# A change to a kernel

A Trainium2 kernel in raw Bass. Each change is traced through the code before it is run; then its result is given, and at the end why.

## The inputs

From the reference program:

~~~python
D_MODEL = 1024
BATCH = 1
SEQ = 512
DEPTH = 1
DEC_BATCH = 1
DEC_SEQ = 64
PAST_LEN = 512
CHUNK = 64
HEAD_DIM = 64
SWA_HEADS = 8
SWA_KV_HEADS = 2
SWA_GROUP = SWA_HEADS // SWA_KV_HEADS
WINDOW = 128
WINDOW_CHUNKS = WINDOW // CHUNK
SB_HEADS = 8
SB_BLOCK = 128
N_BUCKETS = 32
MAX_DISTANCE = 128
D_FF = 4 * D_MODEL
EPS = 1e-6
NEG_INF = -1e30
SWA_Q = SWA_HEADS * HEAD_DIM
SWA_KV = SWA_KV_HEADS * HEAD_DIM
SB_W = SB_HEADS * HEAD_DIM
D_IN = SWA_Q + 2 * SWA_KV + 3 * SB_W + 2 * D_MODEL
SPLITS = (SWA_Q, SWA_Q + SWA_KV, SWA_Q + 2 * SWA_KV, SWA_Q + 2 * SWA_KV + SB_W,
          SWA_Q + 2 * SWA_KV + 2 * SB_W, SWA_Q + 2 * SWA_KV + 3 * SB_W)
kernel_name = "streaming_swa_sink_stickbreak_hybrid_step"
_drawn_inputs = setup_inputs
def setup_inputs(seed: int = 0) -> dict:
    key = jax.random.key(seed)
    ks = jax.random.split(key, 20)
    f = jnp.float32
    def nrm(k, shape, scale):
        return jax.random.normal(k, shape, f) * scale
    swa_cache = min(WINDOW, PAST_LEN)
    return {
        "x_prompt": nrm(ks[0], (BATCH, SEQ, D_MODEL), 1.0),
        "x_sample": nrm(ks[1], (DEC_BATCH, DEC_SEQ, D_MODEL), 1.0),
        "cache_swa_k": nrm(ks[2], (DEPTH, DEC_BATCH, swa_cache, SWA_KV_HEADS, HEAD_DIM), 1.0),
        "cache_swa_v": nrm(ks[3], (DEPTH, DEC_BATCH, swa_cache, SWA_KV_HEADS, HEAD_DIM), 1.0),
        "cache_sb_k": nrm(ks[4], (DEPTH, DEC_BATCH, PAST_LEN, SB_HEADS, HEAD_DIM), 1.0),
        "cache_sb_v": nrm(ks[5], (DEPTH, DEC_BATCH, PAST_LEN, SB_HEADS, HEAD_DIM), 1.0),
        "rel_bias_table": nrm(ks[6], (N_BUCKETS, SWA_HEADS), 0.1),
        "g_norm1": 1.0 + nrm(ks[7], (DEPTH, D_MODEL), 0.05),
        "w_in": nrm(ks[8], (DEPTH, D_MODEL, D_IN), D_MODEL ** -0.5),
        "swa_sinks": nrm(ks[9], (DEPTH, SWA_HEADS), 0.5),
        "w_proj_a": nrm(ks[10], (DEPTH, SWA_Q, D_MODEL), SWA_Q ** -0.5),
        "w_proj_b": nrm(ks[11], (DEPTH, SB_W, D_MODEL), SB_W ** -0.5),
        "w_out": nrm(ks[12], (DEPTH, D_MODEL, D_MODEL), D_MODEL ** -0.5),
        "g_norm2": 1.0 + nrm(ks[13], (DEPTH, D_MODEL), 0.05),
        "w_up": nrm(ks[14], (DEPTH, D_MODEL, D_FF), D_MODEL ** -0.5),
        "w_down": nrm(ks[15], (DEPTH, D_FF, D_MODEL), D_FF ** -0.5),
        "g_final": 1.0 + nrm(ks[16], (D_MODEL,), 0.05),
    }
def setup_inputs(seed=0):
    import zlib
    import numpy as np
    out = dict(_drawn_inputs(seed))
    spreads = {}
    factors = {'cache_sb_k': 2.857, 'rel_bias_table': 8.0, 'swa_sinks': 8.0}
    for name, (base, spread) in spreads.items():
        noise = np.random.default_rng([zlib.crc32(name.encode()), seed]).standard_normal(out[name].shape)
        drawn = base * np.exp(spread * noise) if base else spread * noise
        out[name] = __import__('jax').numpy.asarray(drawn.astype(out[name].dtype))
    for name, factor in factors.items():
        out[name] = (out[name] * factor).astype(out[name].dtype)
    return out
~~~

## The kernel

This version passes the check below. Parts that the changes do not touch are left out, as marked.

~~~python
from contextlib import ExitStack
import numpy as np
import concourse.bass as bass
from concourse import mybir
F32 = mybir.dt.float32
F32R = mybir.dt.float32r
BF16 = mybir.dt.bfloat16
I32 = mybir.dt.int32
ALU = mybir.AluOpType
ACT = mybir.ActivationFunctionType
P = 128
D = 1024
KT = D // P
SEQ, NEW = 512, 64
TOK = SEQ + NEW
# ... lines 16 to 27 left out
NB, RELS = 32, 384
# ... lines 29 to 32 left out
def build(nc, x_prompt, x_sample, cache_swa_k, cache_swa_v, cache_sb_k, cache_sb_v, rel_table, g1, w_in, sinks,
          w_pa, w_pb, w_out, g2, w_up, w_down, gf, consts, onehot, y_prompt, y_sample, p_swa_k, p_swa_v,
          p_sb_k, p_sb_v, s_swa_k, s_swa_v, s_sb_k, s_sb_v):
    with ExitStack() as ctx:
        def sem(name):
            return ctx.enter_context(nc.semaphore(name))
# ... lines 39 to 51 left out
        a_hi = keep("a_hi", [P, KT, TOK], F32R)
        top[0] += 32
        a_lo = keep("a_lo", [P, KT, TOK], F32R)
# ... lines 55 to 58 left out
        ident = keep("ident", [P, P])
# ... lines 60 to 63 left out
        smask = keep("smask", [P, 4 * NEW], BF16)
        gcol = keep("gcol", [P, 2 * KT])
        qscale = keep("qscale", [P, QKV])
        nsink = keep("nsink", [P, SWH])
        ones1 = keep("ones1", [P, 1])
        ss = keep("ss", [P, 8])
        rtok = keep("rtok", [P, 8])
        corr = keep("corr", [P, 8])
        negm = keep("negm", [P, 2, 2])
        snk = keep("snk", [P, 2, 2])
        den = keep("den", [P, 2, 2])
        rden = keep("rden", [P, 2, 2])
        wk = -(-top[0] // 64) * 64
        def work(name, shape, off, dt=F32):
            return at(name, shape, dt, wk + off)
        qkvT = work("qkvT", [P, QKV, TOK], 0)
        sp_hi = work("sp_hi", [P, SBW], 32288, F32R)
        sp_lo = work("sp_lo", [P, SBW], 37920, F32R)
        oa_hi = work("oa_hi", [P, 4, TOK], 43584, F32R)
        oa_lo = work("oa_lo", [P, 4, TOK], 52832, F32R)
        gate = work("gate", [P, KT, TOK], 43584)
        m_a = work("m_a", [P, KT, TOK], 62080)
        ob_hi = work("ob_hi", [P, 4, TOK], 80512, F32R)
        ob_lo = work("ob_lo", [P, 4, TOK], 89760, F32R)
        sp = work("sp", [P, SBW], 8192)
        obt = work("obt", [P, SEQ], 98976)
        cV = work("cV", [P, 4, 512], 0)
        k_st = [at("k_st0", [P, SEQ], F32R, xoff + 10240), at("k_st1", [P, SEQ], F32R, xoff + 12288)]
        q_hi = [at("q_hi0", [P, SEQ], F32R, xoff + 14336), work("q_hi1", [P, SEQ], 0, F32R)]
        q_lo = [at("q_lo0", [P, SEQ], F32R, xoff + 16384), work("q_lo1", [P, SEQ], 2048, F32R)]
        v_st = work("v_st", [P, TT, 2, 2, HD], 4096, F32R)
        vR = at("vR", [P, TT + 1, 512], F32, xoff)
        cKT = at("cKT", [P, 4, PAST], F32, xoff + 10240)
        qa_st = at("qa_st", [P, 2, 4, TOK], F32R, xoff)
        kR = work("kR", [P, TT + 1, 512], 80512)
        ckR = work("ckR", [P, 4, 512], 90784)
        bias = work("bias", [P, SWH, 2 * P], 62080)
        s_sw = work("s_sw", [P, 2, 2, 2 * P], 70272)
        pT_hi = work("pT_hi", [P, 2, 4, P], 74368, F32R)
        pT_lo = work("pT_lo", [P, 2, 4, P], 34592, F32R)
        ka_hi = work("ka_hi", [P, KVH, KEYS], 80512, F32R)
        ka_lo = work("ka_lo", [P, KVH, KEYS], 86144, F32R)
        va_st = work("va_st", [P, 6, KVH, 2, HD], 91808, F32R)
        vaR = work("vaR", [P, 3, P], 97952)
        kaR = work("kaR", [P, 2, P], 99488)
        ckaR = work("ckaR", [P, P], 100512)
        frow = work("frow", [SWH, RELS], 95136)
        oneh = work("oneh", [NB, RELS], 97184)
        table = work("table", [NB, SWH], 99232)
        x_rows = work("x_rows", [P, TT + 1, D], 62080)
        junk = work("junk", [P, D], 82560)
# ... lines 115 to 121 stand in the diff
        F_hi = at("F_hi", [P, 7, 4, HALF], F32R, aoff)
        F_lo = work("F_lo", [P, 7, 4, HALF], 36896, F32R)
        up_t = work("up_t", [P, 2, TOK], 69248)
        up_f = work("up_f", [P, 2, TOK], 73856)
        T_f = work("T_f", [P, 4, HALF], 78464)
        S_f = work("S_f", [P, 4, 4, P], 83072)
        sq = work("sq", [P, 2, TOK], 83072)
        gf_b = work("gf_b", [P, D], 91296)
        rrep2 = work("rrep2", [P, TT + 1, P], 95392)
        sq_sum = work("sq_sum", [P, TOK], 97952)
        x_out = work("x_out", [P, TT + 1, D], 0)
        sq2 = work("sq2", [P, 2, TOK], 20512)
        pan = ctx.enter_context(nc.psum_tensor("pan", [P, 2, 2, 512], F32))
        att = ctx.enter_context(nc.psum_tensor("att", [P, 4, 512], F32))
        x_spill = nc.dram_tensor("x_spill", [P, KT, TOK], F32, kind="Internal").ap()
        rel_rows = nc.dram_tensor("rel_rows", [SWH, RELS], F32, kind="Internal").ap()
        toep = nc.dram_tensor("toep", [P, SWH, RELS], F32, kind="Internal").ap()
        raw_in = [sem("raw_in0"), sem("raw_in1")]
        w_hi_ready, w_lo_ready = sem("w_hi_ready"), sem("w_lo_ready")
        tile_out = sem("tile_out")
        tile_taken = sem("tile_taken")
        x_in, xs_in = [sem("x_in%d" % q) for q in range(4)], sem("xs_in")
        w_first = [sem("w_first0"), sem("w_first1")]
        xa_ready = sem("xa_ready")
# ... lines 146 to 151 stand in the diff
        ss_ready, ss_out, mean_ready, root_ready, rtok_ready = sem("ss_ready"), sem("ss_out"), sem("mean_ready"), sem("root_ready"), sem("rtok_ready")
        rrep_ready, rms_out, rms_ready = sem("rrep_ready"), sem("rms_out"), sem("rms_ready")
        spilled = sem("spilled")
        frow_out, frow_ready, rows_out, toep_out, bias_in = sem("frow_out"), sem("frow_ready"), sem("rows_out"), sem("toep_out"), sem("bias_in")
        ca_in = sem("ca_in")
        va_out, va_hi = sem("va_out"), sem("va_hi")
        sw_staged, sc_out, max_ready = sem("sw_staged"), sem("sc_out"), sem("max_ready")
        exp_ready, den_ready, rden_ready = sem("exp_ready"), sem("den_ready"), sem("rden_ready")
        qa_ready, bias_ready = sem("qa_ready"), sem("bias_ready")
        qa_hi_ready, ka_hi_ready, pT_split = sem("qa_hi_ready"), sem("ka_hi_ready"), sem("pT_split")
        p_ready, pT_out, pT_ready, swo_out, swo_hi, swo_taken = sem("p_ready"), sem("pT_out"), sem("pT_ready"), sem("swo_out"), sem("swo_hi"), sem("swo_taken")
        krows_out, vrows_out, vrows_ready, krows_ready = sem("krows_out"), sem("vrows_out"), sem("vrows_ready"), sem("krows_ready")
        csb_in, ckT_out, ckT_ready = sem("csb_in"), sem("ckT_out"), sem("ckT_ready")
        z_out, nabs_ready, e_ready, l_ready = sem("z_out"), sem("nabs_ready"), sem("e_ready"), sem("l_ready")
        sp_ready, sp_hi_ready, sp_split, tail_out, a_ready = sem("sp_ready"), sem("sp_hi_ready"), sem("sp_split"), sem("tail_out"), sem("a_ready")
        sbo_out, sbo_hi, sbo_taken = sem("sbo_out"), sem("sbo_hi"), sem("sbo_taken")
        kq_hi_ready, kq_ready, v_hi_ready, v_ready = sem("kq_hi_ready"), sem("kq_ready"), sem("v_hi_ready"), sem("v_ready")
        sp_added = sem("sp_added")
        a_hi_ready, a_split, ob_low, obt_ready = sem("a_hi_ready"), sem("a_split"), sem("ob_low"), sem("obt_ready")
        gate_ready, ma_gated = sem("gate_ready"), sem("ma_gated")
        mf_ready, m_hi_ready, m_ready = sem("mf_ready"), sem("m_hi_ready"), sem("m_ready")
        x_back = sem("x_back")
        sq_ready, sq_added, h2_hi_ready, h2_ready = sem("sq_ready"), sem("sq_added"), sem("h2_hi_ready"), sem("h2_ready")
        uf_ready, u_hi_ready = sem("uf_ready"), sem("u_hi_ready")
        t_part, t_ready, t_hi_ready, forms_ready = sem("t_part"), sem("t_ready"), sem("t_hi_ready"), sem("forms_ready")
        sum_ready, d_hi, pair_lo, s_lo = sem("sum_ready"), sem("d_hi"), sem("pair_lo"), sem("s_lo")
        quarter_lo = sem("quarter_lo")
        prod_out, taken = sem("prod_out"), sem("taken")
        xo_out, xo_ready, gf_in, y_ready_v, y_ready_a = sem("xo_out"), sem("xo_ready"), sem("gf_in"), sem("y_ready_v"), sem("y_ready_a")
        zero_ready, newton = sem("zero_ready"), sem("newton")
        stored = sem("stored")
        def sw_cols(t):
            return slice(0, WIN + NEW) if t == TT else slice(P, 2 * P) if t == 0 else slice(0, 2 * P)
        def sw_first(t):
            return 2 * P - WIN - NEW if t == TT else 0
        def sample_pT(kb, kn):
            return att[0:kn, 2, kb * 256:kb * 256 + 256].rearrange("p (e n) -> p e n", e=2)[:, :, 0:NEW]
        def proj_tile(n):
            return 4 * (n // 4) + 2 * (n % 2) + (n // 2) % 2
        def halves(ap):
            return ap.rearrange("p (h t) -> p h t", h=2)
        def pan_out(buf):
            return pan[:, buf, :, 0:HALF]
        def att_wide(pair):
            return att[:, 2 * pair:2 * pair + 2, :].rearrange("p b n -> p (b n)")[:, 0:TOK]
        ACT_X = (1, 3)
        DVE_X = tuple(k for k in range(KT) if k not in ACT_X)
        def x_bank(k):
            return att[:, k % 3, :]
        def landed(slot, count):
            return count - 32 if slot == 0 else count
# ... lines 203 to 215 left out
        V_BANKS = (att[:, 3], pan[:, 1, 0], pan[:, 1, 1], att[:, 3], att[:, 3])
# ... lines 217 to 236 left out
        def _(sp_):
# ... lines 238 to 248 left out
            def x_piece(q):
                cols = slice(q * 2 * P, (q + 1) * 2 * P)
                sp_.dma_start(x_rows[:, 0:TT, cols], x_prompt.rearrange("(t p) d -> p t d", p=P)[:, :, cols]).then_inc(x_in[q], 16)
# ... lines 252 to 271 left out
            sp_.wait_ge(frow_ready, 1)
# ... lines 273 to 275 left out
            sp_.dma_start(toep, rel_rows.unsqueeze(0).to_broadcast([P, SWH, RELS])).then_inc(toep_out, 16)
# ... lines 277 to 279 left out
            sp_.dma_start(bias[:], bass.AP(toep.tensor, P - 1, [[SWH * RELS - 1, P], [RELS, SWH], [1, 2 * P]])).then_inc(bias_in, 16)
# ... lines 281 to 375 left out
                own, other = slice(q * HD, (q + 1) * HD), slice((1 - q) * HD, (2 - q) * HD)
                nc.gpsimd.tensor_tensor(q_lo[q][own], qkvT[own, i + QB, 0:SEQ], q_hi[q][own].bitcast(F32), ALU.subtract)
                nc.gpsimd.tensor_tensor(k_st[q][other], qkvT[own, i + KB, 0:SEQ], k_st[q][own].bitcast(F32), ALU.subtract)
                nc.gpsimd.tensor_tensor(q_lo[q][other], qkvT[own, i + QB, 0:SEQ], q_hi[q][own].bitcast(F32), ALU.subtract).then_inc(kq_ready, 1)
                pool.wait_ge(kq_ready, i * 2 + (q + 1))
            with pool.Fori(0, 5) as b:
                split_body(b, range(4))
            split_body(5, (0, 1, 2))
            stage_low(0, 0, w_lo_ready, first_panel(5) + 3)
            split_body(5, (3,))
            stage_low(0, 1, w_lo_ready, first_panel(5) + 4)
            def unit_splits(b, stage=True):
                for q in range(2):
                    if q:
                        pool.wait_ge(a_split, b * 6 - 30)
                    split_body(b, (2 * q, 2 * q + 1))
                    if stage:
                        stage_low(b - 5, q, w_lo_ready, first_panel(b) + 2 * q + 2)
            unit_splits(6)
            with pool.Fori(7, 9) as b:
                unit_splits(b)
            unit_splits(9, stage=False)
            with pool.Fori(10, 12) as b:
                for j in range(4):
                    split(slot4(j), 1 - j // 2, j % 2, first_panel(b) + j + 1)
            def up_splits(c):
                for n in range(8):
                    split(slot4(n % 4), 1 - n // 2 % 2, n % 2, up_panel(c, n) + 1)
            def quarter_splits(c, p):
                rs = 1 - p % 2
                pool.wait_ge(d_hi, c * 20 + (5 * p + 1))
                for half in (slice(0, 4), slice(4, KT)):
                    nc.gpsimd.tensor_tensor(w_lo[:, 2, half, :], raw[:, rs, half, 0:P], w_hi[:, 2, half, :].bitcast(F32), ALU.subtract).then_inc(pair_lo, 1)
                pool.wait_ge(d_hi, c * 20 + (5 * p + 3))
                nc.gpsimd.tensor_tensor(w_lo[:, 0, 0:4, :], raw[:, rs, 4:8, P:2 * P], w_hi[:, 0, 0:4, :].bitcast(F32), ALU.subtract).then_inc(pair_lo, 1)
            with pool.Fori(0, 3) as c:
                up_splits(c)
                quarter_splits(c, 0)
            up_splits(3)
            for p in range(4):
                quarter_splits(3, p)
        @block.scalar
        def _(act):
            def round_w(panel, j, loads):
                act.wait_ge(raw_in[1 - j // 2], landed(1 - j // 2, loads * 32))
                act.wait_ge(tile_out, 2 * panel - 6)
                nc.scalar.activation(w_hi[:, slot4(j), :, :], raw[:, 1 - j // 2, :, (j % 2) * P:(j % 2 + 1) * P],
                                     ACT.Copy).then_inc(w_hi_ready, 1)
            def round_at(n):
                act.wait_ge(raw_in[n // 2 % 2], landed(n // 2 % 2, (n // 4 + 1) * 32))
                act.wait_ge(tile_out, 2 * n - 6)
# ... lines 427 to 435 stand in the diff
            def squares(n, t):
                w = width(t)
                if n == 0:
                    act.wait_ge(xs_in, 16)
                elif n == 1:
                    for q in range(4):
                        act.wait_ge(x_in[q], 16)
                if n:
                    act.wait_ge(ss_ready, n)
                nc.scalar.activation(junk[0:w, :], x_rows[0:w, t, :], ACT.Square, accum_out=ss[0:w, t:t + 1]).then_inc(ss_ready, 1)
            def round_first(h):
                act.wait_ge(w_first[h], 16)
                nc.scalar.activation(w_hi[:, 0:2, 4 * h:4 * h + 4, :], raw[:, 0, 4 * h:4 * h + 4, :].rearrange("p k (j n) -> p j k n", j=2),
                                     ACT.Copy).then_inc(w_hi_ready, 1)
            for k in range(KT):
                act.wait_ge(xT_out, k + 1)
                nc.scalar.activation(a_hi[:, k, 0:SEQ], x_bank(k), ACT.Copy, scale=gcol[:, k:k + 1]).then_inc(h_hi_ready, 1)
                if k in ACT_X:
                    nc.scalar.activation(xT[:, k, 0:SEQ], x_bank(k), ACT.Copy).then_inc(xa_ready, 1)
                if k == 0:
                    act.wait_ge(xs_scaled, 1)
                    nc.scalar.activation(a_hi[:, :, SEQ:TOK], xs_g[:], ACT.Copy).then_inc(xs_hi, 1)
                    round_first(0)
                elif k == 4:
                    nc.scalar.activation(xT[:, :, SEQ:TOK], att[:, 3, :].rearrange("p (k n) -> p k n", k=KT), ACT.Copy).then_inc(xs_ready, 1)
                elif k == 2:
                    round_first(1)
            squares(0, TT)
            act.wait_ge(frow_out, 1)
            nc.scalar.activation(frow[:], att[0:SWH, 3, 0:RELS], ACT.Copy).then_inc(frow_ready, 1)
            act.wait_ge(raw_in[1], 32)
            nc.scalar.activation(w_hi[:, 2, :, :], raw[:, 1, :, 0:P], ACT.Copy).then_inc(w_hi_ready, 1)
            for t in range(TT):
                squares(t + 1, t)
            act.wait_ge(mean_ready, 1)
            nc.scalar.activation(rtok[:, 0:TT + 1], ss[:, 0:TT + 1], ACT.Sqrt).then_inc(root_ready, 1)
            nc.scalar.activation(w_hi[:, 3, :, :], raw[:, 1, :, P:2 * P], ACT.Copy).then_inc(w_hi_ready, 1)
            act.preload_act_table_set("natural_log_exp_and_others")
            def qa_high(f):
                act.wait_ge(tile_taken, 2 * (2 + f) + 2)
                for e in range(2):
                    own = slice(e * HD, (e + 1) * HD)
                    last = nc.scalar.activation(qa_st[own, e, f, :], qkvT[own, QA + f, :], ACT.Copy)
                last.then_inc(qa_hi_ready, 1)
            round_at(4)
            act.wait_ge(tile_taken, 2)
            for e in range(KVH):
                own = slice(e * HD, (e + 1) * HD)
                for half in (slice(0, HD), slice(HD, P)):
                    nc.scalar.activation(ka_hi[half, e, 0:SEQ], qkvT[own, KA, 0:SEQ], ACT.Copy)
                    last = nc.scalar.activation(ka_hi[half, e, SEQ + WIN:], qkvT[own, KA, SEQ:TOK], ACT.Copy)
# ... lines 487 to 625 left out
            for n in range(KT):
                act.wait_ge(mf_ready, n + 1)
                nc.scalar.activation(a_hi[:, proj_tile(n), :], mg[:, n % 2, 1, :], ACT.Copy).then_inc(m_hi_ready, 1)
                if n % 2:
                    round_next(9, n // 2)
            for n in range(KT):
                act.wait_ge(tile_taken, 2 * (first_panel(10) + n) + 2)
                nc.scalar.activation(h_hi[:, n, :], xT[:, n, :], ACT.Copy, scale=gcol[:, KT + n:KT + n + 1]).then_inc(h2_hi_ready, 1)
# ... lines 634 to 642 left out
            def pair_high(c, p, step):
# ... lines 644 to 647 left out
                elif step == 1:
                    act.wait_ge(sum_ready, c * 16 + (4 * p + 2))
                    nc.scalar.activation(w_hi[:, 3, :, :], S_f[:, 0:2, :, :].rearrange("p s j n -> p (s j) n"), ACT.Copy).then_inc(d_hi, 1)
                elif step == 2:
# ... lines 652 to 674 left out
                for step, done in enumerate((2, 4, 6, 7)):
                    act.wait_ge(prod_out, c * 28 + (7 * p + done))
                    if p < 3:
                        pair_high(c, p + 1, step)
                    else:
                        round_up(c + 1, step)
            act.preload_act_table(ACT.Sqrt)
            for n in range(8):
                up_tile(0, n, norm=n == 0)
            with act.Fori(0, 3) as c:
                for p in range(4):
                    down_pair(c, p)
                for n in range(8):
                    up_tile(c + 1, n)
            act.preload_act_table(ACT.Sqrt)
            def square(b, tile, cols, taken_by, added):
                act.wait_ge(taken, TAKEN0 + taken_by)
                if added:
                    act.wait_ge(sq_added, added)
                nc.scalar.activation(sq2[:, b, cols], xT[:, tile, cols], ACT.Square).then_inc(sq_ready, 1)
            for p in range(3):
                if p:
                    for b in range(2):
                        square(b, 2 * p - 2 + b, slice(0, TOK), 7 * (12 + p) - 1 + b, 11 + 2 * p - 4 + b + 1 if p > 1 else None)
                down_pair(3, p)
            for b in range(2):
                square(b, 4 + b, slice(0, TOK), 7 * 15 - 1 + b, 14 + b)
            square(0, 6, EARLY, 7 * 15 + 4, 16)
            square(1, 7, EARLY, 7 * 15 + 5, 17)
            square(1, 7, LATE, 7 * 15 + 6, None)
            root(3, slice(0, 2))
            def scale(t, cols):
                return nc.scalar.activation(x_out[:, t, cols], x_out[:, t, cols], ACT.Copy, scale=rtok[:, t:t + 1])
            act.wait_ge(rtok_ready, 3)
            act.wait_ge(xo_ready, 10)
            scale(0, slice(0, D // 2))
            square(0, 6, LATE, 7 * 15 + 7, None)
            scale(0, slice(D // 2, D)).then_inc(y_ready_a, 1)
            root(4, slice(2, TT + 1))
            act.wait_ge(rtok_ready, 4)
            act.wait_ge(xo_ready, 12)
            scale(3, slice(0, D)).then_inc(y_ready_a, 1)
            act.wait_ge(y_ready_a, 2)
            act.dma_start(y_prompt[3 * P:4 * P, :], x_out[:, 3, :]).then_inc(stored, 16)
        @block.vector
        def _(dve):
            nc.vector.memset(mask2[:], 0.0).then_inc(warm_ready, 1)
            nc.vector.memset(ss[:], 1.0).then_inc(zero_ready, 1)
            nc.vector.memset(ones1[:], 1.0).then_inc(taken, TAKEN0)
            for first, last_, value in ((0, 4, SCALE), (4, 6, 1.0), (6, 10, SCALE), (10, QKV, 1.0)):
                nc.vector.memset(qscale[:, first:last_], value)
# ... lines 726 to 731 stand in the diff
                nc.vector.memset(mask2[:, 0:P], NEG)
                nc.vector.tensor_copy(mask2[:, P:2 * P], cst[:, P:2 * P])
                for h in range(4):
                    nc.vector.tensor_copy(smask[:, h * NEW:(h + 1) * NEW], cst[:, 2 * P:2 * P + NEW])
                nc.vector.tensor_scalar(nsink[:], nsink[:], -1.0, None, ALU.mult).then_inc(consts_ready, 1)
# ... lines 737 to 755 stand in the diff
                take_x(k)
            def token_rms(n, spread=True, cols=slice(0, TT + 1)):
                dve.wait_ge(root_ready, n)
                nc.vector.reciprocal(rtok[:, cols], rtok[:, cols]).then_inc(newton, 1)
                dve.wait_ge(newton, 3 * n - 2)
                nc.vector.scalar_tensor_tensor(out=corr[:, cols], in0=rtok[:, cols], scalar=-0.5, in1=rtok[:, cols],
                                               op0=ALU.mult, op1=ALU.mult).then_inc(newton, 1)
                dve.wait_ge(newton, 3 * n - 1)
                nc.vector.tensor_tensor(corr[:, cols], corr[:, cols], ss[:, cols], ALU.mult).then_inc(newton, 1)
                dve.wait_ge(newton, 3 * n)
                nc.vector.scalar_tensor_tensor(out=rtok[:, cols], in0=corr[:, cols], scalar=1.5, in1=rtok[:, cols],
                                               op0=ALU.add, op1=ALU.mult).then_inc(rtok_ready, 1)
                dve.wait_ge(rtok_ready, n)
                if spread:
                    out = (rrep, rrep2)[n - 1]
                    nc.vector.tensor_copy(out[:], rtok[:, 0:TT + 1].unsqueeze(2).to_broadcast([P, TT + 1, P])).then_inc(rrep_ready, 1)
                    dve.wait_ge(rms_out, n)
                    nc.vector.tensor_copy(rms[:], att_wide(0)).then_inc(rms_ready, 1)
                    dve.wait_ge(rms_ready, n)
            constants()
            dve.wait_ge(ss_ready, TT + 1)
            nc.vector.tensor_scalar(ss[:, 0:TT + 1], ss[:, 0:TT + 1], 1.0 / D, EPS, ALU.mult, ALU.add).then_inc(mean_ready, 1)
            token_rms(1)
            def take_qkv(panel, tile, buf, bank=None):
                dve.wait_ge(tile_out, 2 * panel + 2)
                nc.vector.scalar_tensor_tensor(out=halves(qkvT[:, tile, :]), in0=pan_out(buf) if bank is None else bank, scalar=qscale_of(tile),
                                               in1=halves(rms[:]), op0=ALU.mult, op1=ALU.mult).then_inc(tile_taken, 2)
            def qscale_of(tile):
                return qscale[:, bass.ds(tile, 1)] if not isinstance(tile, int) else qscale[:, tile:tile + 1]
            def qa_low(f):
                dve.wait_ge(qa_hi_ready, f + 1)
                for e in range(2):
                    own, other = slice(e * HD, (e + 1) * HD), slice((1 - e) * HD, (2 - e) * HD)
                    last = nc.vector.tensor_tensor(qa_st[other, e, f, :], qkvT[own, QA + f, :], qa_st[own, e, f, :].bitcast(F32), ALU.subtract)
                last.then_inc(qa_ready, 1)
            take_qkv(0, KA, 0)
            take_qkv(1, VA, 1)
            take_qkv(2, QA, 0, att[:, 2:4, 0:HALF])
            dve.wait_ge(consts_ready, 1)
            dve.wait_ge(ka_hi_ready, 1)
            for n in range(KVH):
                own = slice(n * HD, (n + 1) * HD)
                for half in (slice(0, HD), slice(HD, P)):
                    nc.vector.tensor_tensor(ka_lo[half, n, 0:SEQ], qkvT[own, KA, 0:SEQ], ka_hi[own, n, 0:SEQ].bitcast(F32), ALU.subtract)
                    nc.vector.tensor_tensor(ka_lo[half, n, SEQ + WIN:], qkvT[own, KA, SEQ:TOK], ka_hi[own, n, SEQ + WIN:].bitcast(F32), ALU.subtract)
            dve.wait_ge(rows_out, 16)
            dve.wait_ge(va_out, 1)
            new_v, cache_k, prompt_v = att[0:NEW, 1, 0:P], att[:, 1, 3 * P:4 * P], att[:, 0, :]
            for n in range(KVH):
                for half in (slice(0, HD), slice(HD, P)):
# ... lines 806 to 979 left out
            for i in range(4):
                for q in range(2):
# ... lines 982 to 1007 left out
                    elif q and i in (1, 2):
                        gate_m(4 * i - 4)
            take_ob(3, 1)
            def m_low(n):
                dve.wait_ge(m_hi_ready, n + 1)
                nc.vector.tensor_tensor(a_lo[:, proj_tile(n), :], mg[:, n % 2, 1, :], a_hi[:, proj_tile(n), :].bitcast(F32),
# ... lines 1014 to 1026 left out
            for n in range(KT):
# ... lines 1028 to 1030 left out
                nc.vector.scalar_tensor_tensor(out=h_lo[:, n, :], in0=xT[:, n, :], scalar=gcol[:, KT + n:KT + n + 1],
# ... lines 1032 to 1100 left out
            def up_phase(c):
                for n in range(8):
# ... lines 1103 to 1108 left out
                    elif n == 5:
                        low_12(c, 0)
                    elif n == 6:
# ... lines 1112 to 1118 left out
            def take_1(c, p):
                take(c, p, 1, 2 * p, low, pan[:, p % 2, 0, 0:HALF])
            def down_pair(c, p, rows_1=None, rows_2=None, samples=None, adds=None):
                bank_a, bank_c = pan[:, p % 2, 0, 0:HALF], pan[:, p % 2, 1, 0:HALF]
# ... lines 1123 to 1204 left out
            last_a, last_c = pan[:, 1, 0, 0:HALF], pan[:, 1, 1, 0:HALF]
# ... lines 1206 to 1242 left out
            nc.vector.tensor_tensor(x_out[0:NEW, TT, 6 * P:D], pan[0:NEW, 0, 0, 0:2 * P], gf_b[0:NEW, 6 * P:D], ALU.mult).then_inc(xo_ready, 1)
            token_rms(4, spread=False, cols=slice(2, TT + 1))
            dve.wait_ge(xo_ready, 12)
            for t in (2, 4):
                scale_rows(t)
        @block.tensor
        def _(pe):
            def mm3(out, wh, wl, xh, xl, first, last):
                for n, (w, x) in enumerate(((wh, xh), (wh, xl), (wl, xh))):
                    for h in range(2):
                        got = nc.tensor.matmul(out[:, h, 0:HALF], w, x[:, h * HALF:(h + 1) * HALF],
                                               start=first and n == 0, stop=last and n == 2)
                return got
            def panel(number, slot, buf, hi, lo, ks=range(KT), part=(0, KT), ready=None, taken=True, out=None):
                if part[0] == 0:
                    pe.wait_ge(w_lo_ready, number + 1)
                    if taken:
                        pe.wait_ge(tile_taken, 2 * number - 2)
                for n in range(*part):
                    k = ks[n]
                    if ready:
                        pe.wait_ge(ready[0], ready[1] + n + 1)
                    got = mm3(pan[:, buf, :, :] if out is None else out, w_hi[:, slot, k, :], w_lo[:, slot, k, :], hi[:, k, :], lo[:, k, :], n == 0, n == KT - 1)
                if part[1] == KT:
                    got.then_inc(tile_out, 2)
            def half_panel(number, c2, slot, hi, lo, last=None, middle=None):
                if c2 == 0:
                    pe.wait_ge(w_lo_ready, number + 1)
                pe.wait_ge(tile_taken, 2 * number - 1 + c2)
                for k in range(4):
                    if middle and k == 2:
                        middle()
                    if last and k == 3:
                        pe.wait_ge(*last)
                    got = mm3(pan[:, c2, :, :], w_hi[:, slot, 4 * c2 + k, :], w_lo[:, slot, 4 * c2 + k, :], hi[:, k, :], lo[:, k, :], k == 0, k == 3)
                got.then_inc(tile_out, 1)
            pe.wait_ge(warm_ready, 1)
            def on_zeros(n):
                for _ in range(n):
                    nc.tensor.matmul(pan[:, 0, 0, 0:2 * P], mask2[:, 0:P], mask2[:], start=True, stop=True)
            on_zeros(24)
            def x_out_tile(k):
                if k - 3 in ACT_X:
                    pe.wait_ge(h_ready, k - 2)
                elif k >= 3:
                    pe.wait_ge(xT_ready, DVE_X.index(k - 3) + 1)
                for t in range(TT):
                    got = nc.tensor.transpose(x_bank(k)[:, t * P:(t + 1) * P], x_rows[:, t, k * P:(k + 1) * P], ident[:])
                got.then_inc(xT_out, 1)
            def first_step(k):
                pe.wait_ge(h_ready, k + 1)
                for j in range(2):
                    for x in (a_hi, a_lo):
# ... lines 1296 to 1320 stand in the diff
                elif k == KT - 2:
# ... lines 1322 to 1327 stand in the diff
                    for h in range(2):
                        got = nc.tensor.matmul(pan[:, j, h, 0:HALF], w_lo[:, j, k, :], a_hi[:, k, h * HALF:(h + 1) * HALF], start=False, stop=k == KT - 1)
                got.then_inc(tile_out, 2)
            def spread_rms(n, rep):
                pe.wait_ge(rrep_ready, n)
                for t in range(TT + 1):
                    w = width(t)
                    got = nc.tensor.matmul(att_wide(0)[:, t * P:t * P + w], rep[0:w, t, :], ident[0:w, 0:w], start=True, stop=True)
# ... lines 1336 to 1341 stand in the diff
            pe.wait_ge(tile_taken, 4)
            pe.wait_ge(rms_ready, 1)
            pe.wait_ge(ca_in, 32)
            for t in range(TT):
                nc.tensor.transpose(att[:, 0, t * P:(t + 1) * P], qkvT[:, VA, t * P:(t + 1) * P], ident[:])
            nc.tensor.transpose(att[0:NEW, 1, 0:P], qkvT[:, VA, SEQ:TOK], ident[:])
            nc.tensor.transpose(att[:, 1, P:2 * P], qkvT[:, KA, SEQ - P:SEQ], ident[:])
            nc.tensor.transpose(att[0:NEW, 1, 2 * P:3 * P], qkvT[:, KA, SEQ:TOK], ident[:])
            nc.tensor.transpose(att[:, 1, 3 * P:4 * P], ckaR[:], ident[:]).then_inc(va_out, 1)
            for n in range(3, 6):
                panel(n, n % 4, n % 2, a_hi, a_lo)
            def scores(g):
                pair, t, r = g // 5, SW_ORDER[g % 5], g % 2
                k0 = KEYS - 2 * P if t == TT else 0 if t == 0 else (t - 1) * P
                if g >= 2:
                    pe.wait_ge(max_ready, g - 1)
                if g % 5 == 0:
                    pe.wait_ge(qa_ready, pair + 1)
                for e in range(2):
                    for part in (ka_hi, ka_lo):
                        got = nc.tensor.matmul(att[0:width(t), r, e * 256:(e + 1) * 256], qa_st[:, e, pair, t * P:t * P + width(t)],
                                               part[:, pair // 2, k0:k0 + 256], start=part is ka_hi, stop=part is ka_lo)
                got.then_inc(sc_out, 1)
            def key_blocks(t):
                return [(0, TT, P), (1, TT + 1, NEW)] if t == TT else [(1, 0, P)] if t == 0 else [(0, t - 1, P), (1, t, P)]
            def transpose_p(g):
                t, r = SW_ORDER[g % 5], g % 2
                w = width(t)
                pe.wait_ge(p_ready, g + 1)
                if g:
                    pe.wait_ge(pT_split, g)
                for kb, _, kn in key_blocks(t):
                    for e in range(2):
                        c = (2 * kb + e) * P
                        got = nc.tensor.transpose(att[0:kn, 2, c:c + w], s_sw[0:w, r, e, kb * P:kb * P + kn], ident[0:w, 0:w])
                got.then_inc(pT_out, 1)
            def values(g):
                t, r = SW_ORDER[g % 5], g % 2
                pe.wait_ge(pT_split, g + 1)
                if g:
                    pe.wait_ge(swo_taken, g)
                terms = [(*block, *parts) for block in key_blocks(t) for parts in ((0, pT_hi), (0, pT_lo), (1, pT_hi))]
                for m, (kb, vt, kn, v_part, p_part) in enumerate(terms):
                    got = nc.tensor.matmul(att[0:HD, 3, 0:256].rearrange("p (e n) -> p e n", e=2)[:, :, 0:width(t)],
                                           va_st[0:kn, vt, g // 10, v_part, :], p_part[0:kn, r, 2 * kb:2 * kb + 2, 0:width(t)],
                                           start=m == 0, stop=m == len(terms) - 1)
                got.then_inc(swo_out, 1)
            def fill(before, steps):
                for step in range(before, before + steps):
                    n, k = 7 + step // KT, step % KT
                    panel(n, n % 4, n % 2, a_hi, a_lo, part=(k, k + 1))
# ... lines 1393 to 1395 left out
            panel(6, 2, 0, a_hi, a_lo)
# ... lines 1397 to 1404 left out
            def rows(first, t, bank, count):
                n = width(t)
                for f in range(4):
                    got = nc.tensor.transpose(bank[0:n, f * P:(f + 1) * P], qkvT[:, first + f, t * P:t * P + n], ident[:])
# ... lines 1409 to 1416 left out
            def cache_k(j):
# ... lines 1418 to 1421 left out
                for k in range(4):
                    got = nc.tensor.transpose(att[:, 2 + j % 2, k * P:(k + 1) * P], ckR[:, k, j * P:(j + 1) * P], ident[:])
                got.then_inc(ckT_out, 1)
            for n, steps in ((15, ((k_rows, 0), (k_rows, 1), None, (k_rows, 2), (k_rows, 3))),
                             (16, ((k_rows, 4), None, (cache_k, 0), (cache_k, 1))),
                             (17, ((cache_k, 2), (cache_k, 3), None))):
                panel(n, n % 4, n % 2, a_hi, a_lo, part=(0, 4))
                for step in steps:
                    if step is None:
                        panel(n, n % 4, n % 2, a_hi, a_lo, part=(4, KT))
# ... lines 1432 to 1521 left out
            with pe.Fori(0, 4) as i:
                for q in range(2):
# ... lines 1524 to 1528 left out
                    panel(number, slot4(2 * q), 0, a_hi, a_lo)
                    panel(number + 1, slot4(2 * q + 1), 1, a_hi, a_lo, part=(0, 4))
                    tails(u, PROMPT_ORDER, prompt_tails,
                          before_last=lambda: panel(number + 1, slot4(2 * q + 1), 1, a_hi, a_lo, part=(4, 6)))
                    panel(number + 1, slot4(2 * q + 1), 1, a_hi, a_lo, part=(6, KT))
# ... lines 1534 to 1547 left out
            for j in range(4):
                panel(first_panel(10) + j, slot4(j), j % 2, a_hi, a_lo, ks=[proj_tile(n) for n in range(KT)], ready=(m_ready, 0) if j == 0 else None)
            for j in range(4):
                panel(first_panel(11) + j, slot4(j), j % 2, a_hi, a_lo)
# ... lines 1552 to 1571 left out
            def down_pair(c, p, rows_1=None, rows_2=None, samples=None):
# ... lines 1573 to 1586 left out
                bank_a, bank_c = pan[:, p % 2, 0, 0:HALF], pan[:, p % 2, 1, 0:HALF]
# ... lines 1588 to 1643 left out
            def x_rows_out(p, b):
# ... lines 1645 to 1647 left out
                for t in range(TT):
                    got = nc.tensor.transpose(att[:, 3 - b, t * P:(t + 1) * P], xT[:, 2 * p + b, t * P:(t + 1) * P], ident[:])
                got.then_inc(xo_out, 1)
            def x_samples_out(p):
                pe.wait_ge(xo_ready, 3 * p + 1)
                for b in range(2):
                    got = nc.tensor.transpose(att[0:NEW, 3, b * P:(b + 1) * P], xT[:, 2 * p + b, SEQ:TOK], ident[:])
# ... lines 1655 to 1658 left out
            last_a, last_c = pan[:, 1, 0, 0:HALF], pan[:, 1, 1, 0:HALF]
# ... lines 1660 to 1663 left out
            def last_rows(half, bank, tiles=(0, 1)):
                for t in range(2):
                    for b in tiles:
                        got = nc.tensor.transpose(bank[:, (2 * t + b) * P:(2 * t + b + 1) * P], xT[:, 6 + b, (2 * half + t) * P:(2 * half + t + 1) * P], ident[:])
# ... lines 1668 to 1708 left out
            for b in range(2):
                got = nc.tensor.transpose(pan[0:NEW, 0, 0, b * P:(b + 1) * P], xT[:, 6 + b, SEQ:TOK], ident[:])
            got.then_inc(xo_out, 1)
def bucket_onehot():
    rel = np.arange(RELS) - (2 * P - 1)
# ... lines 1714 to 1722 left out
def kernel(**inputs):
# ... lines 1724 to 1727 left out
    arrays = {
# ... lines 1729 to 1731 left out
        "rel_table": x["rel_bias_table"], "g1": x["g_norm1"][0], "w_in": x["w_in"][0], "sinks": x["swa_sinks"][0],
        "w_pa": x["w_proj_a"][0], "w_pb": x["w_proj_b"][0], "w_out": x["w_out"][0], "g2": x["g_norm2"][0],
# ... lines 1734 to 1747 left out
~~~

## The check

Each version is built for the chip and then run in the instruction-level simulator with its race detector on. The run must end, and the outputs must be finite and agree with the reference within bounds. A version can fail by a data race, a semaphore race, a deadlock, NaN or inf, wrong values, a read of memory that it has not written, or a refusal by the build. The simulator fills memory that was never written with NaN and refuses most reads of bytes that still belong to an earlier tile.

## Change 1, to the kernel above

~~~diff
--- before.py
+++ after.py
@@ -115,7 +115,8 @@
         xs_g = work("xs_g", [P, KT, NEW], 36896)
         rrep = work("rrep", [P, TT + 1, P], 86656)
         cst = work("cst", [P, 320], 89216)
-        grow = work("grow", [2 * KT, P], 99360)
+        grow = work("grow", [KT, P], 99360)
+        grow2 = work("grow2", [KT, P], 99872)
         mg = work("mg", [P, 2, 2, TOK], 0)
         h_hi = work("h_hi", [P, KT, TOK], 0, F32R)
         h_lo = work("h_lo", [P, KT, TOK], 18464, F32R)
@@ -146,6 +147,7 @@
         warm_ready, xs_out, xs_scaled, xs_hi, hs_ready, xs_ready = (sem("warm_ready"), sem("xs_out"), sem("xs_scaled"), sem("xs_hi"),
                                                                     sem("hs_ready"), sem("xs_ready"))
         ident_in, grow_in, const_in = sem("ident_in"), sem("grow_in"), sem("const_in")
+        grow2_in = sem("grow2_in")
         consts_ready = sem("consts_ready")
         gcol_out, gcol_ready = sem("gcol_out"), sem("gcol_ready")
         xT_out, xT_ready, h_hi_ready, h_ready = sem("xT_out"), sem("xT_ready"), sem("h_hi_ready"), sem("h_ready")
@@ -427,9 +429,9 @@
                 nc.scalar.activation(w_hi[:, n % 4, :, :], raw[:, n // 2 % 2, :, (n % 2) * P:(n % 2 + 1) * P], ACT.Copy).then_inc(w_hi_ready, 1)
             def round_next(b, j):
                 round_w(first_panel(b) + 4 + j, j, b + 2 + (j // 2))
+            act.dma_start(grow[:], g1.rearrange("(k p) -> k p", p=P)).then_inc(grow_in, 16)
             act.dma_start(ident[:], consts[:, 0:P]).then_inc(ident_in, 16)
-            act.dma_start(grow[0:KT, :], g1.rearrange("(k p) -> k p", p=P)).then_inc(grow_in, 16)
-            act.dma_start(grow[KT:2 * KT, :], g2.rearrange("(k p) -> k p", p=P)).then_inc(grow_in, 16)
+            act.dma_start(grow2[:], g2.rearrange("(k p) -> k p", p=P)).then_inc(grow2_in, 16)
             act.preload_act_table(ACT.Sqrt)
             act.wait_ge(zero_ready, 1)
             act.wait_ge(gcol_ready, 1)
@@ -726,6 +728,8 @@
             def constants():
                 dve.wait_ge(ident_in, 16)
                 dve.wait_ge(const_in, 4 * 16)
+                dve.wait_ge(gcol_out, 2)
+                nc.vector.tensor_copy(gcol[:, KT:2 * KT], att[:, 3, RELS:RELS + KT]).then_inc(gcol_ready, 1)
                 nc.vector.tensor_copy(suffix[:], cst[:, 0:P])
                 nc.vector.tensor_scalar(prefix[:], cst[:, 0:P], -1.0, -1.0, ALU.mult, ALU.add)
                 nc.vector.tensor_copy(ident_b[:], ident[:])
@@ -737,19 +741,20 @@
             def take_x(k):
                 nc.vector.tensor_copy(xT[:, k, 0:SEQ], x_bank(k)).then_inc(xT_ready, 1)
             dve.wait_ge(gcol_out, 1)
-            nc.vector.tensor_copy(gcol[:], pan[:, 1, 1, 0:2 * KT]).then_inc(gcol_ready, 1)
+            nc.vector.tensor_copy(gcol[:, 0:KT], pan[:, 1, 1, 0:KT]).then_inc(gcol_ready, 1)
             dve.wait_ge(gcol_ready, 1)
             dve.wait_ge(xs_out, 1)
             nc.vector.tensor_tensor(xs_g[:], att[:, 3, :].rearrange("p (k n) -> p k n", k=KT), gcol[:, 0:KT].unsqueeze(2).to_broadcast([P, KT, NEW]),
                                     ALU.mult).then_inc(xs_scaled, 1)
-            dve.wait_ge(xs_hi, 1)
-            nc.vector.tensor_tensor(a_lo[:, :, SEQ:TOK], xs_g[:], a_hi[:, :, SEQ:TOK].bitcast(F32), ALU.subtract).then_inc(hs_ready, 1)
             for k in range(KT):
                 if k in ACT_X:
                     dve.wait_ge(xa_ready, ACT_X.index(k) + 1)
                 dve.wait_ge(h_hi_ready, k + 1)
                 nc.vector.scalar_tensor_tensor(out=a_lo[:, k, 0:SEQ], in0=x_bank(k), scalar=gcol[:, k:k + 1],
                                                in1=a_hi[:, k, 0:SEQ].bitcast(F32), op0=ALU.mult, op1=ALU.subtract).then_inc(h_ready, 1)
+                if k == 0:
+                    dve.wait_ge(xs_hi, 1)
+                    nc.vector.tensor_tensor(a_lo[:, :, SEQ:TOK], xs_g[:], a_hi[:, :, SEQ:TOK].bitcast(F32), ALU.subtract).then_inc(hs_ready, 1)
                 if k in DVE_X and k < KT - 3:
                     take_x(k)
             for k in range(KT - 3, KT):
@@ -1296,25 +1301,26 @@
                         for h in range(2):
                             nc.tensor.matmul(pan[:, j, h, 0:HALF], w_hi[:, j, k, :], x[:, k, h * HALF:(h + 1) * HALF], start=k == 0 and x is a_hi, stop=False)
             pe.wait_ge(ident_in, 16)
+            pe.wait_ge(grow_in, 16)
+            nc.tensor.transpose(pan[:, 1, 1, 0:KT], grow[:], ident[0:KT, 0:KT]).then_inc(gcol_out, 1)
             pe.wait_ge(x_in[0], 16)
             x_out_tile(0)
-            pe.wait_ge(grow_in, 2 * 16)
-            nc.tensor.transpose(pan[:, 1, 1, 0:2 * KT], grow[:], ident[0:2 * KT, 0:2 * KT]).then_inc(gcol_out, 1)
             pe.wait_ge(xs_in, 16)
             for k in range(KT):
                 got = nc.tensor.transpose(att[:, 3, k * NEW:(k + 1) * NEW], x_rows[0:NEW, TT, k * P:(k + 1) * P], ident[0:NEW, 0:NEW])
             got.then_inc(xs_out, 1)
             x_out_tile(1)
             on_zeros(12)
-            pe.wait_ge(x_in[1], 16)
-            x_out_tile(2)
             pe.wait_ge(gcol_ready, 1)
             pe.wait_ge(hs_ready, 1)
             for k in range(KT):
                 if k % 4 == 0:
                     pe.wait_ge(w_hi_ready, k // 4 + 1)
                 first_step(k)
-                if k in (1, 3):
+                if k == 0:
+                    pe.wait_ge(x_in[1], 16)
+                    x_out_tile(2)
+                elif k in (1, 3):
                     pe.wait_ge(x_in[(k + 3) // 2], 16)
                 if k + 3 < KT:
                     x_out_tile(k + 3)
@@ -1322,6 +1328,8 @@
                     pe.wait_ge(xs_ready, 1)
                     pe.wait_ge(const_in, 4 * 16)
                     nc.tensor.matmul(att[0:SWH, 3, 0:RELS], table[:], oneh[:], start=True, stop=True).then_inc(frow_out, 1)
+                    pe.wait_ge(grow2_in, 16)
+                    nc.tensor.transpose(att[:, 3, RELS:RELS + KT], grow2[:], ident[0:KT, 0:KT]).then_inc(gcol_out, 1)
             for j in range(2):
                 pe.wait_ge(w_lo_ready, j + 1)
                 for k in range(KT):
@@ -1336,6 +1344,7 @@
                 got.then_inc(rms_out, 1)
             pe.wait_ge(xT_ready, len(DVE_X))
             pe.wait_ge(frow_ready, 1)
+            pe.wait_ge(gcol_ready, 2)
             panel(2, 2, 0, a_hi, a_lo, part=(0, 4), taken=False, out=att[:, 2:4, :])
             spread_rms(1, rrep)
             panel(2, 2, 0, a_hi, a_lo, part=(4, KT), out=att[:, 2:4, :])
~~~

### Trace

1. The hunks, in order.
- `grow` shrinks to [KT, P] at 99360, and `grow2` [KT, P] appears at 99872.
- Semaphore `grow2_in` is added.
- ACT issues the g1 load first (`grow_in`, 16), then ident, then g2 into `grow2` (`grow2_in`, 16).
- DVE `constants()` waits `gcol_out` 2, then copies `att[:, 3, RELS:RELS + KT]` into `gcol[:, KT:2 * KT]`, making `gcol_ready` 2.
- DVE's first gcol copy is cut to 8 columns of `pan[:, 1, 1]`, and the a_lo sample subtraction moves into k == 0 of the loop.
- PE transposes `grow` first. Tile 2 moves behind `first_step(0)`. A transpose of `grow2` into att bank 3, columns 384:392, follows the frow matmul.
- PE waits `gcol_ready` 2 before panel 2.

2. Space and addresses. A [8, 128] fp32 row takes 512 bytes: `grow` covers 99360..99872 and `grow2` 99872..100384. `table` ends at 99232 + 32 = 99264 and `oneh` at 98720. `ckaR`, loaded by DMA, starts at 100512. `kaR` (99488..100512) does cover both rows. It belongs to the stage with the cached and new keys; its writer is not printed. The old `grow` already shared bytes with it, and the new `grow2` is read by PE before panel 2. No clash shows in the printed lines.

3. Operands. `grow[:]` is 8 partitions by 128, identity `ident[0:KT, 0:KT]`, output 128 by 8 in fp32. The second output occupies columns 384..391 of a 512-column bank, so it stays in one bank. DVE reads one PSUM input. All are legal. Each transpose follows the wait for its own row: `grow_in` 16 and `grow2_in` 16, each with a single DMA on its semaphore. `ident_in` is awaited before both.

4. Could the new order deadlock? PE: gcol_out 1, tile 0 (xT_out 1), xs_out, tile 1, then waits `gcol_ready` 1 and `hs_ready` 1. DVE meets gcol_out 1 and xs_out, makes `xs_scaled`, then k = 0 waits `h_hi_ready` 1. ACT has gcol_ready 1 and xT_out 1, so it gives h_hi_ready 1, then passes xs_scaled and gives xs_hi. DVE gives h_ready 1, passes `xs_hi` 1, gives hs_ready 1. PE enters `first_step(0)` with w_hi_ready 1 from `round_first(0)`. No cycle.

5. Later trips. After first_step(0), tile 2 goes to bank 2, never used by an earlier x tile. Tile 3 goes to bank 0 and waits `xT_ready` 1, from take_x(0), issued after the moved subtraction. first_step(1) needs h_ready 2, from tile 1 already out. Tile 4 in bank 1 waits h_ready 2. first_step(2) needs h_ready 3, from tile 2, issued two steps before. Tile 7 waits `DVE_X.index(4)+1` = 3, from take_x(0), (2), (4). At k = 6 PE waits `xs_ready` from ACT's k = 4, which needs xT_out 5. All are met, and `w_hi_ready` 2 comes from ACT's k = 2.

6. Does the moved subtraction leave a_lo samples unwritten at first use? first_step reads all of `x[:, k, ...]`, but PE still waits `hs_ready` 1 before the loop. Its source xs_g was awaited through xs_hi, and the prompt columns it sits beside are disjoint.

7. Can the doubled semaphores be met by the wrong increment? `gcol_ready` 1 is awaited by ACT, DVE and PE before PE issues the second transpose: PE reaches it only after hs_ready and xs_ready, and xs_ready comes from ACT past its own wait. DVE's wait for gcol_out 1 likewise precedes hs_ready. Both pairs are separated.

8. Are gcol's upper columns ready for h2? PE waits `gcol_ready` 2 before panel 2, and the tile_out and tile_taken chain of panels 10 and up carries that to ACT and DVE. Could DVE's wait for gcol_out 2 in `constants()` block? PE's k = 6 needs h_ready 7, produced in DVE's loop before `constants()`, so it does not.

9. Bank traffic of the first transpose: it writes pan[:, 1, 1] while `on_zeros` writes pan[:, 0, 0], a different bank, and `first_step` with j = 1 waits gcol_ready 1. Clean.

10. Bank traffic of the second transpose. PE issues
`nc.tensor.matmul(att[0:SWH, 3, 0:RELS], ...).then_inc(frow_out, 1)`, then waits only `grow2_in` 16, then writes `att[:, 3, RELS:RELS + KT]`. ACT, on `frow_out` 1, runs `nc.scalar.activation(frow[:], att[0:SWH, 3, 0:RELS], ACT.Copy).then_inc(frow_ready, 1)`. Is the transpose ordered after that read? `pe.wait_ge(frow_ready, 1)` stands further down, before panel 2, behind the transpose. `grow2_in` is a DMA count unrelated to ACT's read. Ordered before it? ACT waits `frow_out`, raised by the matmul, and does not wait gcol_out 2. Neither direction holds.

11. Do they touch the same memory? Columns 0:384 against 384:392, so bytes are disjoint. Yet ACT reads partitions 0..7 of bank 3 and PE writes partitions 0..127 of it, so quadrant 0 is common. The Trainium skill's page "PSUM — Partial Sum Buffer" states that two engines on one bank and quadrant at once collide even at disjoint columns, with wrong data for the reader, and that guarding must go by bank and quadrant.

12. The DVE copy adds a second pair. It reads bank 3, all partitions, after `gcol_out` 2. ACT's frow read is unordered against it as well: `constants()` waits ident_in, const_in and gcol_out, none raised by ACT's frow copy. The same page counts read against read as a collision.

13. Could timing hide it? ACT runs its k = 7 work and `squares(0, TT)`, about a microsecond, before the frow read, while PE's transpose is short; if grow2 has landed, the transpose probably finishes first. DVE's copy comes after its tail of take_x(5..7), near ACT's read. Nothing but duration separates them. Before the change bank 3 had one writer and one reader here, with frow_ready closing it.

14. Does the second transpose damage frow's data? It clears bits, not bytes, and no accumulation is open in bank 3; panel 2 starts its own group there. So values alone would survive absent a collision.

15. Weighing. Deadlock, semaphore values, spaces and operands close. What stays open is att bank 3: PE's `grow2` transpose against ACT's frow read, and DVE's gcol copy against that same read. The forecast is a bank conflict reported as a race. The residual chance of passing lies in the bytes being disjoint and the durations possibly keeping them apart.

Verdict before the run: it fails with a data race (chance of passing: 36 in 100).

### Result

The version failed with a data race.

~~~text
PsumBankConflict: PSUM bank conflict (core 0): Activation READ(att) and the earlier PE WRITE(att) both use PSUM bank 7, partitions 0-31, and nothing orders them: the earlier instruction is PE instruction #135 and engine Activation is only synchronized with PE instructions through #134.
Prior Instruction I-4086 :  PE Matmult wait:S[grow2_in]>=16 out=[dt.float32@att_set+1920:[[2048, 128], [1, 8]]] in=[dt.float32@ident_56_set:[[128, 8], [1, 8]], dt.float32@grow2_116_set:[[128, 8], [1, 128]]] start_tensor_calc=True stop_tensor_calc=True is_transpose=True tile_size=(32, 128) tile_position=(0, 0)  update:S[gcol_out]++1
Current Instruction I-767 : ACT Activation wait:S[frow_out]>=1 out=[dt.float32@frow_107_set:[[384, 8], [1, 384]]] in=[dt.float32@att_set+1536:[[2048, 8], [1, 384]], 0, 1, 0] func=ActivationFunctionType.Copy  update:S[frow_ready]++1
~~~

## Trying a fix

Step 10 found this: PE #135 is the `grow2` transpose after `grow2_in`, bank 7 is att bank 3, and the Activation READ is the `frow` copy. ACT knows PE only through #134, the `frow_out` matmul. Waiting `frow_ready` before the transpose also orders step 12's DVE copy.

~~~diff
--- before.py
+++ after.py
@@ -1329,4 +1329,5 @@
                     pe.wait_ge(const_in, 4 * 16)
                     nc.tensor.matmul(att[0:SWH, 3, 0:RELS], table[:], oneh[:], start=True, stop=True).then_inc(frow_out, 1)
+                    pe.wait_ge(frow_ready, 1)
                     pe.wait_ge(grow2_in, 16)
                     nc.tensor.transpose(att[:, 3, RELS:RELS + KT], grow2[:], ident[0:KT, 0:KT]).then_inc(gcol_out, 1)
~~~

`frow_ready` 1 follows ACT's read, so the transpose, `gcol_out` 2 and DVE's copy all come after it. The new risk is a cycle at k = 6: ACT still needs `xT_out` 8, `xs_in` and `frow_out`, all given without PE's later steps, since tile 7 goes out at k = 4. No count or address changes. A hidden fault among left-out lines is the main remaining risk; a pass is likely. Chance of passing: 88 in 100.

The patched version passed the check.

The run confirms that waiting on `frow_ready` before the `grow2` transpose removes the conflict and brings no deadlock; the patched version was not run on a chip. The patch cures the fault, keeping the whole change. It holds the transpose, and `first_step(7)` behind it, until ACT's `frow` copy is done. The transpose could instead follow the existing `pe.wait_ge(frow_ready, 1)` before panel 2, untested here.

## Why change 1 failed

The Trainium skill's page "PSUM — Partial Sum Buffer" gives the rule: guard PSUM by bank and quadrant, not by address.

On a chip an overlap raises `PSUM_COLLISION` and can give the reader wrong data. Whether these two would overlap in time is not run. The kernel before change 1 had no `grow2` transpose into this bank, and its `frow_ready` wait kept panel 2 behind the read.

The trace in hindsight. The forecast was right. Steps 10 and 11 decided it.

Step 2 is false in "does cover both rows". `kaR` starts at 99488 and `grow` at 99360, so the first 128 bytes of `grow` lie outside it, within `vaR` (97952..99488). The verdict is unaffected. The same step leaves the writer of `kaR` to left-out lines.

Step 13's durations are estimates, and a duration does not supply the missing order.

Step 12's second pair, DVE's copy against ACT's read, is real by the code but not named in the message. The patched version orders it through PE: the transpose follows `frow_ready`, and the copy follows `gcol_out` 2.

To carry over. When a change adds a read or a write to a PSUM bank, even at columns that nothing else uses, check that every other engine's access to that bank and quadrant is ordered with it, reads against reads included. A completion count raised by an earlier instruction does not cover a later one on the same engine.
